# Rescheduling of the key/value phase: convolution square sums on TensorE against weight feeding and centred squares on ScalarE

A Trainium2 kernel in raw Bass, reviewed for correctness before it was run.

## The reference

~~~python
import math
import jax, jax.numpy as jnp
from jax import lax
import numpy as np
D_MODEL = 1024
BATCH = 1
SEQ = 512
DEPTH = 1
MEM_LEN = 256
CONV_CH = D_MODEL
CONV_K = 31
DIFF_HEADS = D_MODEL // 128
DIFF_HEAD_DIM = 64
DIFF_V_DIM = 2 * DIFF_HEAD_DIM
DIFF_WIDTH = DIFF_HEADS * DIFF_V_DIM
X_HEADS = 4
X_HEAD_DIM = D_MODEL // X_HEADS
X_WIDTH = X_HEADS * X_HEAD_DIM
N_BRANCH = 3
Q_BLOCK = 128
IN_SIZES = (
    2 * CONV_CH,
    CONV_CH,
    DIFF_WIDTH,
    DIFF_WIDTH,
    DIFF_WIDTH,
    DIFF_WIDTH,
    X_WIDTH,
    X_WIDTH,
    N_BRANCH * D_MODEL,
)
IN_COLS = sum(IN_SIZES)
IN_SPLITS = tuple(int(c) for c in np.cumsum(IN_SIZES)[:-1])
def rms_norm(x, g, eps=1e-6):
    xf = x.astype(jnp.float32)
    y = xf * lax.rsqrt(jnp.mean(xf * xf, axis=-1, keepdims=True) + eps)
    return (y * g.astype(jnp.float32)).astype(x.dtype)
def layer_norm(x, g, b, eps=1e-5):
    xf = x.astype(jnp.float32)
    mu = jnp.mean(xf, axis=-1, keepdims=True)
    xc = xf - mu
    y = xc * lax.rsqrt(jnp.mean(xc * xc, axis=-1, keepdims=True) + eps)
    return (y * g.astype(jnp.float32) + b.astype(jnp.float32)).astype(x.dtype)
def alibi_slopes(n_heads):
    return 2.0 ** (-8.0 * jnp.arange(1, n_heads + 1, dtype=jnp.float32) / n_heads)
def lambda_init_for(layer_idx):
    return 0.8 - 0.6 * math.exp(-0.3 * layer_idx)
def conformer_conv_branch(a_glu, gate, dw, dw_b, ln_g, ln_b, w_proj):
    a, b = jnp.split(a_glu, 2, axis=-1)
    u = a * jax.nn.sigmoid(b)
    u = lax.conv_general_dilated(
        u, dw[:, None, :], window_strides=(1,), padding=[(CONV_K - 1, 0)],
        dimension_numbers=("NWC", "WIO", "NWC"), feature_group_count=CONV_CH) + dw_b
    u = layer_norm(u, ln_g, ln_b)
    u = jax.nn.silu(u) * jax.nn.silu(gate)
    return u @ w_proj
def differential_attention_branch(q, k, v, gate, qn_g, kn_g, lq1, lk1, lq2, lk2,
                                  subln_g, w_proj, lambda_init):
    B, S = q.shape[0], q.shape[1]
    H, d = DIFF_HEADS, DIFF_HEAD_DIM
    nb = S // Q_BLOCK
    q = rms_norm(q.reshape(B, S, H, 2, d), qn_g)
    k = rms_norm(k.reshape(B, S, H, 2, d), kn_g)
    kt = k.transpose(0, 2, 3, 1, 4)
    vt = v.reshape(B, S, H, DIFF_V_DIM).transpose(0, 2, 1, 3)
    qb = q.reshape(B, nb, Q_BLOCK, H, 2, d).transpose(1, 0, 3, 4, 2, 5)
    lam = (jnp.exp(jnp.sum(lq1.astype(jnp.float32) * lk1.astype(jnp.float32)))
           - jnp.exp(jnp.sum(lq2.astype(jnp.float32) * lk2.astype(jnp.float32)))
           + lambda_init)
    slopes = alibi_slopes(H)
    scale = DIFF_HEAD_DIM ** -0.5
    kpos = jnp.arange(S)
    def one_block(args):
        qblk, t0 = args
        tpos = t0 + jnp.arange(Q_BLOCK)
        dist = (tpos[:, None] - kpos[None, :]).astype(jnp.float32)
        bias = -slopes[:, None, None] * dist
        s = jnp.einsum("bhmqd,bhmkd->bhmqk", qblk, kt).astype(jnp.float32) * scale
        s = s + bias[None, :, None]
        s = jnp.where(dist >= 0, s, -jnp.inf)
        p = jax.nn.softmax(s, axis=-1)
        a = (p[:, :, 0] - lam * p[:, :, 1]).astype(vt.dtype)
        return jnp.einsum("bhqk,bhkd->bhqd", a, vt)
    o = lax.map(one_block, (qb, jnp.arange(nb) * Q_BLOCK))
    o = o.transpose(1, 0, 3, 2, 4).reshape(B, S, H, DIFF_V_DIM)
    o = rms_norm(o, subln_g) * (1.0 - lambda_init)
    o = o.reshape(B, S, DIFF_WIDTH) * jax.nn.silu(gate)
    return o @ w_proj
def memory_cross_attention_branch(q, gate, mem_h, w_mem_kv, qn_g, kn_g, w_proj):
    B, S = q.shape[0], q.shape[1]
    M = mem_h.shape[1]
    k, v = jnp.split(mem_h @ w_mem_kv, 2, axis=-1)
    q = rms_norm(q.reshape(B, S, X_HEADS, X_HEAD_DIM), qn_g)
    k = rms_norm(k.reshape(B, M, X_HEADS, X_HEAD_DIM), kn_g)
    v = v.reshape(B, M, X_HEADS, X_HEAD_DIM)
    s = jnp.einsum("bshd,bmhd->bhsm", q, k).astype(jnp.float32) * (X_HEAD_DIM ** -0.5)
    p = jax.nn.softmax(s, axis=-1).astype(v.dtype)
    o = jnp.einsum("bhsm,bmhd->bshd", p, v).reshape(B, S, X_WIDTH) * jax.nn.silu(gate)
    return o @ w_proj
def first_inputs(seed: int = 0) -> dict:
    key = jax.random.key(seed)
    ks = jax.random.split(key, 24)
    f32 = jnp.float32
    L, D = DEPTH, D_MODEL
    def nrm(k, shape, scale):
        return jax.random.normal(k, shape, f32) * scale
    def gain(k, shape):
        return 1.0 + 0.05 * jax.random.normal(k, shape, f32)
    return {
        "x": jax.random.normal(ks[0], (BATCH, SEQ, D), f32),
        "mem": jax.random.normal(ks[1], (BATCH, MEM_LEN, D), f32),
        "norm_g": gain(ks[2], (L, D)),
        "mem_norm_g": gain(ks[3], (L, D)),
        "w_in": nrm(ks[4], (L, D, IN_COLS), D ** -0.5),
        "conv_dw": nrm(ks[5], (L, CONV_K, CONV_CH), CONV_K ** -0.5),
        "conv_dw_b": nrm(ks[6], (L, CONV_CH), 0.02),
        "conv_ln_g": gain(ks[7], (L, CONV_CH)),
        "conv_ln_b": nrm(ks[8], (L, CONV_CH), 0.02),
        "w_conv_proj": nrm(ks[9], (L, CONV_CH, D), CONV_CH ** -0.5),
        "diff_qn_g": gain(ks[10], (L, DIFF_HEAD_DIM)),
        "diff_kn_g": gain(ks[11], (L, DIFF_HEAD_DIM)),
        "lambda_q1": nrm(ks[12], (L, DIFF_HEAD_DIM), 0.1),
        "lambda_k1": nrm(ks[13], (L, DIFF_HEAD_DIM), 0.1),
        "lambda_q2": nrm(ks[14], (L, DIFF_HEAD_DIM), 0.1),
        "lambda_k2": nrm(ks[15], (L, DIFF_HEAD_DIM), 0.1),
        "diff_subln_g": gain(ks[16], (L, DIFF_V_DIM)),
        "w_diff_proj": nrm(ks[17], (L, DIFF_WIDTH, D), DIFF_WIDTH ** -0.5),
        "w_mem_kv": nrm(ks[18], (L, D, 2 * X_WIDTH), D ** -0.5),
        "x_qn_g": gain(ks[19], (L, X_HEAD_DIM)),
        "x_kn_g": gain(ks[20], (L, X_HEAD_DIM)),
        "w_x_proj": nrm(ks[21], (L, X_WIDTH, D), X_WIDTH ** -0.5),
        "w_out": nrm(ks[22], (L, D, D), D ** -0.5),
    }
def first_block(x, mem, norm_g, mem_norm_g, w_in, conv_dw, conv_dw_b, conv_ln_g, conv_ln_b,
              w_conv_proj, diff_qn_g, diff_kn_g, lambda_q1, lambda_k1, lambda_q2, lambda_k2,
              diff_subln_g, w_diff_proj, w_mem_kv, x_qn_g, x_kn_g, w_x_proj, w_out):
    B, S, D = x.shape
    for l in range(DEPTH):
        h = rms_norm(x, norm_g[l])
        mem_h = rms_norm(mem, mem_norm_g[l])
        (c_glu, c_gate, d_q, d_k, d_v, d_gate, x_q, x_gate, merge) = jnp.split(
            h @ w_in[l], IN_SPLITS, axis=-1)
        y_conv = conformer_conv_branch(c_glu, c_gate, conv_dw[l], conv_dw_b[l],
                                       conv_ln_g[l], conv_ln_b[l], w_conv_proj[l])
        y_diff = differential_attention_branch(
            d_q, d_k, d_v, d_gate, diff_qn_g[l], diff_kn_g[l], lambda_q1[l], lambda_k1[l],
            lambda_q2[l], lambda_k2[l], diff_subln_g[l], w_diff_proj[l], lambda_init_for(l))
        y_mem = memory_cross_attention_branch(x_q, x_gate, mem_h, w_mem_kv[l],
                                              x_qn_g[l], x_kn_g[l], w_x_proj[l])
        g = jax.nn.sigmoid(merge.reshape(B, S, N_BRANCH, D))
        y = g[:, :, 0] * y_conv + g[:, :, 1] * y_diff + g[:, :, 2] * y_mem
        x = x + y @ w_out[l]
    return x
MIX_A = D_MODEL // 2
MIX_B = D_MODEL - MIX_A
CHUNK = 128
A_GROUPS = 4
A_GROUP_DIM = MIX_A // A_GROUPS
B_HEAD_DIM = 64
B_HEADS = MIX_B // B_HEAD_DIM
LORA_W = 64
LORA_A = 64
LORA_G = 160
RWKV_COLS = 3 * MIX_B + LORA_W + LORA_A + LORA_G
IN_COLS_2 = 2 * MIX_A + RWKV_COLS
FFN_HIDDEN = ((8 * D_MODEL + 3 * 256 - 1) // (3 * 256)) * 256
ALPHA = (2 * DEPTH) ** 0.25
BETA = (8 * DEPTH) ** -0.25
LN_EPS = 1e-5
GN_EPS = 64e-5
def layer_norm_2(x, g, b, eps=LN_EPS):
    xf = x.astype(jnp.float32)
    mu = jnp.mean(xf, axis=-1, keepdims=True)
    var = jnp.mean(jnp.square(xf - mu), axis=-1, keepdims=True)
    y = (xf - mu) * lax.rsqrt(var + eps)
    return (y * g.astype(jnp.float32) + b.astype(jnp.float32)).astype(x.dtype)
def token_shift(p):
    return jnp.pad(p, ((0, 0), (1, 0), (0, 0)))[:, :-1]
def gmlp_spatial_gating(pu, pv, ln_g, ln_b, w_s, b_s):
    B, S, _ = pu.shape
    nc = S // CHUNK
    u = jax.nn.gelu(pu)
    v = layer_norm_2(jax.nn.gelu(pv), ln_g, ln_b)
    vc = v.reshape(B, nc, CHUNK, A_GROUPS, A_GROUP_DIM)
    mask = jnp.tril(jnp.ones((CHUNK, CHUNK), dtype=w_s.dtype))
    s = jnp.einsum('gts,bnsgd->bntgd', w_s * mask, vc) + b_s.T[None, None, :, :, None]
    return u * s.reshape(B, S, MIX_A)
def _rwkv7_step(S, inp):
    r, w, k, v, a, b = inp
    sa = jnp.einsum('bhij,bhj->bhi', S, a)
    S = S * w[:, :, None, :] + sa[..., None] * b[:, :, None, :] + v[..., None] * k[:, :, None, :]
    y = jnp.einsum('bhij,bhj->bhi', S, r)
    return S, y
def rwkv7_time_mix(p, mu, w0, w_up, a0, a_up, g_up, k_k, k_a, r_k, lnx_g, lnx_b):
    B, S, _ = p.shape
    p = p + (token_shift(p) - p) * mu
    r, k, v = p[..., :MIX_B], p[..., MIX_B:2 * MIX_B], p[..., 2 * MIX_B:3 * MIX_B]
    o = 3 * MIX_B
    wd = p[..., o:o + LORA_W]
    ad = p[..., o + LORA_W:o + LORA_W + LORA_A]
    gd = p[..., o + LORA_W + LORA_A:]
    f32 = jnp.float32
    wlog = -jax.nn.softplus(-(w0 + jnp.tanh(wd) @ w_up).astype(f32)) - 0.5
    decay = jnp.exp(-jnp.exp(wlog))
    a = jax.nn.sigmoid((a0 + ad @ a_up).astype(f32))
    g = jax.nn.sigmoid(gd) @ g_up
    rf, kf, vf = r.astype(f32), k.astype(f32), v.astype(f32)
    heads = lambda t: t.reshape(B, S, B_HEADS, B_HEAD_DIM)
    kk = heads(kf * k_k.astype(f32))
    kk = kk / jnp.maximum(jnp.sqrt(jnp.sum(kk * kk, axis=-1, keepdims=True)), 1e-12)
    kf = kf * (1.0 + (a - 1.0) * k_a.astype(f32))
    rh, kh, vh, wh, ah = heads(rf), heads(kf), heads(vf), heads(decay), heads(a)
    xs = tuple(jnp.swapaxes(t, 0, 1) for t in (rh, wh, kh, vh, -kk, kk * ah))
    S0 = jnp.zeros((B, B_HEADS, B_HEAD_DIM, B_HEAD_DIM), f32)
    _, y = lax.scan(_rwkv7_step, S0, xs)
    y = jnp.swapaxes(y, 0, 1)
    mu_y = jnp.mean(y, axis=-1, keepdims=True)
    var_y = jnp.mean(jnp.square(y - mu_y), axis=-1, keepdims=True)
    y = ((y - mu_y) * lax.rsqrt(var_y + GN_EPS)).reshape(B, S, MIX_B)
    y = y * lnx_g.astype(f32) + lnx_b.astype(f32)
    bonus = jnp.sum(rh * kh * r_k.astype(f32), axis=-1, keepdims=True) * vh
    y = y + bonus.reshape(B, S, MIX_B)
    return (y * g.astype(f32)).astype(p.dtype)
def second_inputs(seed: int = 0) -> dict:
    key = jax.random.key(seed)
    ks = jax.random.split(key, 32)
    L, D = DEPTH, D_MODEL
    f32 = jnp.float32
    nrm = lambda k, shape, s: jax.random.normal(k, shape, f32) * s
    return {
        "x": nrm(ks[0], (BATCH, SEQ, D), 1.0),
        "c": nrm(ks[1], (BATCH, D), 1.0),
        "emb_ln_g": 1.0 + nrm(ks[2], (D,), 0.05),
        "emb_ln_b": nrm(ks[3], (D,), 0.02),
        "w_ada": nrm(ks[4], (L, D, 6 * D), 0.5 * D ** -0.5),
        "b_ada": nrm(ks[5], (L, 6 * D), 0.02),
        "w_in": nrm(ks[6], (L, D, IN_COLS_2), D ** -0.5),
        "mu_shift": jax.random.uniform(ks[7], (L, RWKV_COLS), f32),
        "sg_ln_g": 1.0 + nrm(ks[8], (L, MIX_A), 0.05),
        "sg_ln_b": nrm(ks[9], (L, MIX_A), 0.02),
        "w_s": nrm(ks[10], (L, A_GROUPS, CHUNK, CHUNK), CHUNK ** -0.5),
        "b_s": 1.0 + nrm(ks[11], (L, A_GROUPS, CHUNK), 0.1),
        "w0": jax.random.uniform(ks[12], (L, MIX_B), f32, -6.0, 1.0),
        "w_up": nrm(ks[13], (L, LORA_W, MIX_B), LORA_W ** -0.5),
        "a0": nrm(ks[14], (L, MIX_B), 0.1),
        "a_up": nrm(ks[15], (L, LORA_A, MIX_B), LORA_A ** -0.5),
        "g_up": nrm(ks[16], (L, LORA_G, MIX_B), LORA_G ** -0.5),
        "k_k": 0.85 + nrm(ks[17], (L, MIX_B), 0.05),
        "k_a": 1.0 + nrm(ks[18], (L, MIX_B), 0.05),
        "r_k": nrm(ks[19], (L, B_HEADS, B_HEAD_DIM), 0.1),
        "lnx_g": 1.0 + nrm(ks[20], (L, MIX_B), 0.05),
        "lnx_b": nrm(ks[21], (L, MIX_B), 0.02),
        "w_out": nrm(ks[22], (L, D, D), BETA * D ** -0.5),
        "ln1_g": 1.0 + nrm(ks[23], (L, D), 0.05),
        "ln1_b": nrm(ks[24], (L, D), 0.02),
        "w_ffn_in": nrm(ks[25], (L, D, 2 * FFN_HIDDEN), D ** -0.5),
        "w_ffn_out": nrm(ks[26], (L, FFN_HIDDEN, D), BETA * FFN_HIDDEN ** -0.5),
        "ln2_g": 1.0 + nrm(ks[27], (L, D), 0.05),
        "ln2_b": nrm(ks[28], (L, D), 0.02),
    }
def second_block(x, c, emb_ln_g, emb_ln_b, w_ada, b_ada, w_in, mu_shift, sg_ln_g, sg_ln_b, w_s, b_s,
              w0, w_up, a0, a_up, g_up, k_k, k_a, r_k, lnx_g, lnx_b, w_out, ln1_g, ln1_b,
              w_ffn_in, w_ffn_out, ln2_g, ln2_b):
    x = layer_norm_2(x, emb_ln_g, emb_ln_b)
    cs = jax.nn.silu(c)
    for l in range(DEPTH):
        mod = cs @ w_ada[l] + b_ada[l]
        sh1, sc1, gt1, sh2, sc2, gt2 = [m[:, None, :] for m in jnp.split(mod, 6, axis=-1)]
        h = x * (1.0 + sc1) + sh1
        p = h @ w_in[l]
        y_a = gmlp_spatial_gating(p[..., :MIX_A], p[..., MIX_A:2 * MIX_A],
                                  sg_ln_g[l], sg_ln_b[l], w_s[l], b_s[l])
        y_b = rwkv7_time_mix(p[..., 2 * MIX_A:], mu_shift[l], w0[l], w_up[l], a0[l], a_up[l],
                             g_up[l], k_k[l], k_a[l], r_k[l], lnx_g[l], lnx_b[l])
        mix = jnp.concatenate([y_a, y_b], axis=-1) @ w_out[l]
        x = layer_norm_2(ALPHA * x + gt1 * mix, ln1_g[l], ln1_b[l])
        h = x * (1.0 + sc2) + sh2
        gu = h @ w_ffn_in[l]
        f = (jax.nn.silu(gu[..., :FFN_HIDDEN]) * gu[..., FFN_HIDDEN:]) @ w_ffn_out[l]
        x = layer_norm_2(ALPHA * x + gt2 * f, ln2_g[l], ln2_b[l])
    return x
def setup_inputs(seed=0):
    out = dict(first_inputs(seed))
    for name, value in second_inputs(seed + 1).items():
        if name != "x":
            out[name + "_2"] = value
    return out
def reference(
    x, mem, norm_g, mem_norm_g, w_in, conv_dw, conv_dw_b, conv_ln_g, conv_ln_b, w_conv_proj,
    diff_qn_g, diff_kn_g, lambda_q1, lambda_k1, lambda_q2, lambda_k2, diff_subln_g, w_diff_proj,
    w_mem_kv, x_qn_g, x_kn_g, w_x_proj, w_out, c_2, emb_ln_g_2, emb_ln_b_2, w_ada_2, b_ada_2,
    w_in_2, mu_shift_2, sg_ln_g_2, sg_ln_b_2, w_s_2, b_s_2, w0_2, w_up_2, a0_2, a_up_2, g_up_2,
    k_k_2, k_a_2, r_k_2, lnx_g_2, lnx_b_2, w_out_2, ln1_g_2, ln1_b_2, w_ffn_in_2, w_ffn_out_2,
    ln2_g_2, ln2_b_2,
):
    x = first_block(
        x, mem, norm_g, mem_norm_g, w_in, conv_dw, conv_dw_b, conv_ln_g, conv_ln_b, w_conv_proj,
        diff_qn_g, diff_kn_g, lambda_q1, lambda_k1, lambda_q2, lambda_k2, diff_subln_g,
        w_diff_proj, w_mem_kv, x_qn_g, x_kn_g, w_x_proj, w_out,
    )
    return second_block(
        x, c_2, emb_ln_g_2, emb_ln_b_2, w_ada_2, b_ada_2, w_in_2, mu_shift_2, sg_ln_g_2,
        sg_ln_b_2, w_s_2, b_s_2, w0_2, w_up_2, a0_2, a_up_2, g_up_2, k_k_2, k_a_2, r_k_2,
        lnx_g_2, lnx_b_2, w_out_2, ln1_g_2, ln1_b_2, w_ffn_in_2, w_ffn_out_2, ln2_g_2, ln2_b_2,
    )
_drawn_inputs = setup_inputs
def setup_inputs(seed=0):
    import zlib
    import numpy as np
    out = dict(_drawn_inputs(seed))
    spreads = {}
    factors = {'mem_norm_g': 8.0,
     'conv_dw_b': 7.106,
     'conv_ln_g': 5.176,
     'conv_ln_b': 31.511,
     'diff_qn_g': 4.538,
     'diff_kn_g': 4.833,
     'lambda_q1': 3.237,
     'lambda_q2': 200.0,
     'diff_subln_g': 4.407,
     'x_qn_g': 8.0,
     'x_kn_g': 8.0,
     'emb_ln_b_2': 2.793,
     'b_ada_2': 4.839,
     'sg_ln_g_2': 29.589,
     'sg_ln_b_2': 64.0,
     'b_s_2': 7.138,
     'w_up_2': 8.0,
     'a0_2': 8.0,
     'a_up_2': 3.065,
     'k_k_2': 182.474,
     'k_a_2': 8.0,
     'r_k_2': 3.428,
     'lnx_g_2': 28.423,
     'lnx_b_2': 64.0,
     'ln1_b_2': 2.82,
     'ln2_b_2': 2.905}
    for name, (base, spread) in spreads.items():
        noise = np.random.default_rng([zlib.crc32(name.encode()), seed]).standard_normal(out[name].shape)
        drawn = base * np.exp(spread * noise) if base else spread * noise
        out[name] = __import__('jax').numpy.asarray(drawn.astype(out[name].dtype))
    for name, factor in factors.items():
        out[name] = (out[name] * factor).astype(out[name].dtype)
    return out
~~~

## The kernel before

This version deadlocked:

~~~text
DeadlockException: Deadlock detected!
simulate(): machine quiescent with 58 timeline(s) still parked — deadlock:
  core 0 I-1183: parked on SemWait { wait: SyncWait { sync_type: semaphore, id: 113, ant_name: Some("product"), wait_mode: sem_ge_imm, wait_value: Some(47), wait_reg: None }, receive_overhead_ns: 8 }
  core 0 I-1185: parked on DeviceAcquire { device: Engine { engine: Activation, component: WAIT_STAGE }, role: OTHER, parts: DeviceParts { mask: 65535, mode: 0 } }
  core 0 I-344: parked on SemWait { wait: SyncWait { sync_type: semaphore, id: 112, ant_name: Some("weight_lo_pool"), wait_mode: sem_ge_imm, wait_value: Some(44), wait_reg: None }, receive_overhead_ns: 0 }
  core 0 I-3841: parked on SemWait { wait: SyncWait { sync_type: semaphore, id: 146, ant_name: Some("conv_r"), wait_mode: sem_ge_imm, wait_value: Some(1), wait_reg: None }, receive_overhead_ns: 7 }
  core 0 I-3842: parked on DeviceAcquire { device: Engine { engine: DVE, component: WAIT_STAGE }, role: OTHER, parts: DeviceParts { mask: 65535, mode: 0 } }
  core 0 I-3844: parked on DeviceAcquire { device: Engine { engine: DVE, component: WAIT_STAGE }, role: OTHER, parts: DeviceParts { mask: 65535, mode: 0 } }
  core 0 I-3846: parked on DeviceAcquire { device: Engine { engine: DVE, component: WAIT_STAGE }, role: OTHER, parts: DeviceParts { mask: 65535, mode: 0 } }
  core 0 I-3848: parked on DeviceAcquire { device: Engine { engine: DVE, component: WAIT_STAGE }, role: OTHER, parts: DeviceParts { mask: 65535, mode: 0 } }
[cut]
~~~

Parts that the change does not touch are left out, as marked.

~~~python
import itertools
import math
import numpy as np
import concourse.bass as bass
from concourse import mybir
FP32 = mybir.dt.float32
FP32R = mybir.dt.float32r
ACT = mybir.ActivationFunctionType
ALU = mybir.AluOpType
AX = mybir.AxisListType.X
P = 128
D = 1024
S = 512
M = 256
KT = D // P
TT = S // P
MT = M // P
CONV_K = 31
PAD = CONV_K - 1
HEADS = 8
HALF = 64
X_HEADS = 4
X_DIM = D // X_HEADS
LAMBDA_INIT = 0.8 - 0.6 * math.exp(-0.3 * 0)
MIX = D // 2
FW = MIX // P
FFN = ((8 * D + 3 * 256 - 1) // (3 * 256)) * 256
FT = FFN // P
ALPHA = 2 ** 0.25
CHUNK = 64
NC = S // CHUNK
UNIT = 1024
MASKED = -1e30
LOG2_SHIFT = 20
LN_EXP = "natural_log_exp_and_others"
RAW, SPLIT = 4, 3
LEAD = {1: 5, 2: 6}
DV_AT = {0: 0, 5: 1}
SHIFT_ORDER = (12, 13, 14, 0, 4, 1, 5, 8, 9, 2, 6, 10, 3, 7, 11)
OUT_FEEDS = (4, 8, 12)
HEAD_STEPS = {6: 2, 7: 2, 8: 2, 9: 2, 10: 2, 11: 2, 12: 2, 13: 2, 14: 2}
ROW_SPOT = {"emb": "even", "ln1": "odd", "ln2": "even", "sg": "sg"}
Y_AT_STEP = {8: (0, 1), 9: (2,), 10: (3,), 11: (4,), 12: (5,), 13: (6,)}
COLUMN_VECTORS = [
# ... lines 45 to 50 left out
COLUMN_AT = {}
# ... lines 52 to 55 left out
N_COLUMNS = _n
W_IN_AT = {"conv_a": 0, "conv_b": 1024, "conv_gate": 2048, "dq": 3072, "dk": 4096, "dv": 5120,
           "d_gate": 6144, "xq": 7168, "x_gate": 8192, "merge": 9216}
GATE_OF = {0: 0, 1: 2, 2: 1}
# ... lines 60 to 130 left out
TAKEN_BY = {"conv_b": "act", "conv_a": "dve", "conv_gate": "act", "merge": "act", "proj": "dve",
            "xq": "dve", "x_gate": "act", "dq": "dve", "dk": "dve", "d_gate": "act", "pu": "act",
            "ffn_g": "act", "ffn_u": "dve"}
TILES = {"xk": MT, "xv": MT, "dv": TT, "w_out": TT, "pv": TT, "w_out_2": TT, "ffn_out": TT}
# ... lines 135 to 204 left out
def build(nc, dram, out):
# ... lines 206 to 211 left out
    def signal(name, step=1):
        signals.append(Signal(nc.alloc_semaphore(name), step))
        return signals[-1]
    def chain(name):
        chains.append(Chain(nc.alloc_semaphore(name)))
# ... lines 217 to 235 left out
    Y_AT = usable.at
    H_AT = Y_AT + 16384
    B_AT = H_AT + 32768
    M_AT = B_AT + 32768
    END = nc.sbuf_usable_end
# ... lines 241 to 312 left out
    AR = here("AR", [P, FW, 2, S])
# ... lines 314 to 317 left out
    for n in range(2):
        LM0, LM1 = there(f"LM{n}a", [P, 2, TT, 3 * CHUNK]), here(f"LM{n}k", [P, 2, TT, 2 * CHUNK])
        V, Y, AL = here(f"V{n}", [P, 8, CHUNK]), here(f"Y{n}", [P, 8, CHUNK]), there(f"AL{n}", [P, 8, 2, CHUNK])
# ... lines 321 to 342 left out
    banks = [nc.alloc_psum_tensor(f"bank{n}", [P, 512], FP32) for n in range(8)]
# ... lines 344 to 463 left out
    def activate(act, o, i, func, bias=0.0, scale=1.0, accum=None):
        if func in (ACT.Exp, ACT.Ln) and table[0] != LN_EXP:
            act.preload_act_table_set(LN_EXP)
            table[0] = LN_EXP
# ... lines 468 to 475 left out
    def given_back(u):
        label = plan[u][0]
        if label[0] in TILES and label[0] != "ffn_out" and label[-1] == KT // 2 - 1:
            return product.at(*label[:-1], "tile", TILES[label[0]] - 1)
        return product.at(*label)
# ... lines 481 to 497 left out
    def feed_lo(dve, count=1):
        for _ in range(count):
            while progress["lo"] < len(plan):
# ... lines 501 to 503 left out
                if plan[u][2] == "A":
                    _, v, k = plan[u][0]
                    dve.wait_ge(*raw_loaded[u % RAW].at(u))
                    if v == 0 and k == 0:
                        dve.wait_ge(*silu_row_ready.at())
                    dve.scalar_tensor_tensor(out=slot, in0=slot, scalar=1.0, in1=silu_row[:, :], op0=ALU.mult, op1=ALU.mult,
                                             accum_out=mod[:, v, k:k + 1]).then_inc(*ada_done.up(u))
                    continue
                if u + 1 < len(plan) and plan[u + 1][0][0] == "ffn_out":
                    dve_scale(dve, u + 1)
                if u not in by_pool:
# ... lines 515 to 537 left out
    def pool_program(pool):
# ... lines 539 to 616 left out
        for part in range(2):
# ... lines 618 to 621 left out
            for n in range(6):
                done = pool.tensor_copy(levels[lanes, n, :], wide_levels[lanes, n, across])
                done.then_inc(*(masks_ready.up() if part == 1 and n == 5 else pool_own.up()))
        pool.wait_ge(*masks_ready.at())
        pool.wait_ge(*ws_loaded.at())
# ... lines 627 to 640 left out
    def feature_unit(pe, label, bank, rhs, width=S, mid=None, ready=None):
# ... lines 642 to 644 left out
        for k in range(KT):
            if ready:
                pe.wait_ge(*ready(k))
            done = mm3(pe, bank[:, 0:width], (hi[:, cut(k)], lo[:, cut(k)]), (rhs[0][:, k, 0:width], rhs[1][:, k, 0:width]),
                       k == 0, k == KT - 1)
            if k == KT // 2 - 1 and mid:
                mid()
        done.then_inc(*product.up(*label))
# ... lines 653 to 671 left out
            yield
    def token_rows(pe, label, out_banks, lhs, turn):
        last = KT // 2 - 1
        for t in range(TT):
            for pair in range(1, last + 1):
                if t == 0:
                    pe.wait_ge(*lo_ready(index[(*label, pair)]))
                hi, lo = parts[turn_of[index[(*label, pair)]] % SPLIT]
                for j in range(2):
                    k = 2 * pair + j
                    done = mm3(pe, out_banks[t], (lhs[0][:, k, cut(t)], lhs[1][:, k, cut(t)]),
                               (hi[:, cut(j, 512)], lo[:, cut(j, 512)]), False, k == KT - 1)
                if pair == last:
                    done.then_inc(*product.up(*label, "tile", t))
                elif t == TT - 1:
                    done.then_inc(*product.up(*label, pair))
            if t == 2:
                turn()
    def unit_bank(pe, label):
        return units.take(pe, label, taken[TAKEN_BY[label[0]]], *label)
    def turn_places(what):
        return mem_places if what == "mem" else side
    def turned_last(what, k):
        return k if what in ("x", "mem") else k | 1
    def turned_bank(what, g, k):
        return turn_places(what)[what, g, turned_last(what, k)][:, cut(k % 2, M)]
    def turned_columns(g):
        return cut(g, M)
    def pe_turn_pair(pe, what, tiles, g, pair):
        for k in (2 * pair, 2 * pair + 1):
            if k == 2 * pair or turned_last(what, k - 1) != k:
                last = turned_last(what, k)
                turn_places(what).take(pe, (what, g, last), turned_lo, what, g, last)
            for n in range(2):
                if k == 0:
                    pe.wait_ge(*row_ready.at(what, 2 * g + n))
                done = pe.transpose(turned_bank(what, g, k)[:, cut(n)], tiles[2 * g + n][:, cut(k)], ident[:, :])
            done.then_inc(*turned.up(what, g, k))
    def pe_turn_group(pe, what, tiles, g):
        for pair in range(KT // 2):
            pe_turn_pair(pe, what, tiles, g, pair)
    def pe_program(pe):
        pe.wait_ge(*consts.at())
        pe_turn_group(pe, "x", x_in, 0)
        pe_turn_group(pe, "x", x_in, 1)
        for n in range(KT - 1):
            feature_unit(pe, ("conv_b", n), unit_bank(pe, ("conv_b", n)), h_T,
                         ready=(lambda k: turned_lo.at("x", 1, k)) if n == 0 else None)
            feature_unit(pe, ("conv_a", n), unit_bank(pe, ("conv_a", n)), h_T)
            feature_unit(pe, ("conv_gate", n), unit_bank(pe, ("conv_gate", n)), h_T)
            if 2 <= n < 6:
                pe_turn_pair(pe, "mem", mem_in, 0, n - 2)
            feature_unit(pe, ("merge", 0, n), unit_bank(pe, ("merge", 0, n)), h_T,
                         mid=(lambda: pe_conv_mean(pe, n - 1)) if n else None)
        pe_last_tile(pe)
        pe_keys(pe)
        pe_cross(pe)
        pe_differential(pe)
        pe_first_out(pe)
        pe_second_in(pe)
        pe_rwkv(pe)
        pe_second_out(pe)
        pe_ffn(pe)
    def pe_conv_mean(pe, n):
        bank = stats.take(pe, "mean", conv_normed, KT - 1) if n == 0 else stats["mean"]
        pe.wait_ge(*conv_done.at(n))
        done = pe.matmul(bank, ones_all[:, :], conv[:, n, :], start=n == 0, stop=n == KT - 1)
        if n == KT - 1:
            done.then_inc(*conv_mean.up())
    def pe_conv_squares(pe, n):
        bank = square_places.take(pe, "conv_sq", conv_r) if n == 0 else square_places["conv_sq"]
        pe.wait_ge(*conv_sq.at(n))
        pe.matmul(bank, ones_all[:, :], sq_ring["conv", n], start=n == 0, stop=n == KT - 1).then_inc(*conv_summed.up(n))
    def pe_key_pair(pe, half, pair, out_banks):
        token_unit(pe, ("xk", half), pair, out_banks, mem_T, lambda t: key_places.take(pe, ("xk", half, t), key_rows, half, t))
    def pe_key_turn(pe, half):
        for t in range(MT):
            pe.wait_ge(*key_rows.at(half, t))
        for h in (2 * half, 2 * half + 1):
            key_places.take(pe, ("xk turned", h), norm_lo, "xk", h, 1)
            for c in range(2):
                for t in range(MT):
                    done = pe.transpose(key_turned_bank(h, c)[:, cut(t)], norm_ring["xk", half, t][:, cut(2 * (h % 2) + c)], ident[:, :])
            done.then_inc(*key_turned.up(h))
    def pe_last_tile(pe):
        n = KT - 1
        def at_merge():
            pe_conv_mean(pe, n - 1)
        feature_unit(pe, ("conv_b", n), unit_bank(pe, ("conv_b", n)), h_T)
        feature_unit(pe, ("conv_a", n), unit_bank(pe, ("conv_a", n)), h_T)
        pe.wait_ge(*turned_lo.at("mem", 0, KT - 1))
        out_banks = []
        for pair in range(KT // 2):
            pe_key_pair(pe, 0, pair, out_banks)
        feature_unit(pe, ("conv_gate", n), unit_bank(pe, ("conv_gate", n)), h_T)
        feature_unit(pe, ("merge", 0, n), unit_bank(pe, ("merge", 0, n)), h_T, mid=at_merge)
    def pe_keys(pe):
        out_banks = []
        for pair in range(KT // 2):
            pe_key_pair(pe, 1, pair, out_banks)
            if pair == 0:
                pe_key_turn(pe, 0)
            if pair == 2:
                pe_conv_mean(pe, KT - 1)
        for half in range(2):
            out_banks = []
            for pair in range(KT // 2):
                token_unit(pe, ("xv", half), pair, out_banks, mem_T, lambda t: value_places.take(pe, ("xv", half, t), v_lo, "x", half, t))
                if half == 0 and pair == 1:
                    pe_key_turn(pe, 1)
                for n in range(3 * pair, min(3 * pair + 3, KT)) if half == 0 else ():
                    pe_conv_squares(pe, n)
    def pe_cross_scores(pe, h, t):
        bank = side.take(pe, ("xs", h, t), expd, "x", h, t)
        if t == 0:
            pe.wait_ge(*norm_lo.at("xq", h, 1))
        for c in range(2):
            done = mm3(pe, bank[:, 0:M], (q_x[h % 2][0][:, c, cut(t)], q_x[h % 2][1][:, c, cut(t)]),
                       (k_x[0][:, 2 * h + c, :], k_x[1][:, 2 * h + c, :]), c == 0, c == 1)
        done.then_inc(*score.up("x", h, t))
    def pe_cross_turn(pe, h, t):
        bank = side.take(pe, ("xt", h, t), p_lo, "x", h, t)
        pe.wait_ge(*mixed.at("x", h, t))
        for j in range(MT):
            done = pe.transpose(bank[:, cut(j)], p_ring["x", h, t][:, cut(j)], ident[:, :])
        done.then_inc(*p_turned.up("x", h, t))
    def pe_cross_value(pe, h, c):
        bank = side.take(pe, ("xo", h, c), o_gated, "x", h, c)
        if c == 0:
            pe.wait_ge(*p_lo.at("x", h, TT - 1))
        cols = cut(2 * h + c)
        for j in range(MT):
            done = mm3(pe, bank, (v_x[0][:, j, cols], v_x[1][:, j, cols]), (p_T[0][:, j, :], p_T[1][:, j, :]), j == 0,
                       j == MT - 1)
        done.then_inc(*value.up("x", h, c))
    def pe_cross(pe):
        def first_scores():
            pe_cross_scores(pe, h - 1, 0)
            pe_cross_scores(pe, h - 1, 1)
        def first_turns():
            pe_cross_turn(pe, h - 1, 0)
            pe_cross_turn(pe, h - 1, 1)
        def query_sum():
            bank = stats.take(pe, ("xq", h), norm_r, "xq", h)
            for c in range(2):
                pe.wait_ge(*norm_sq.at("xq", h, c))
                done = pe.matmul(bank, ones_all[:, :], norm_ring_q["xq", h, c], start=c == 0, stop=c == 1)
            done.then_inc(*norm_sum.up("xq", h))
        def second_value():
            pe_cross_value(pe, h - 1, 1)
        for h in range(X_HEADS):
            if h == 1:
                for d in range(KT):
                    feature_unit(pe, ("proj", 0, d), unit_bank(pe, ("proj", 0, d)), branch,
                                 ready=(lambda k: branch_lo.at("conv", k)) if d == 0 else None)
                pe.wait_ge(*norm_lo.at("xk", X_HEADS - 1, 1))
                pe.wait_ge(*v_lo.at("x", 1, MT - 1))
            later = h > 0
            if h == 0:
                feature_unit(pe, ("x_gate", 0), unit_bank(pe, ("x_gate", 0)), h_T)
            feature_unit(pe, ("xq", 2 * h), unit_bank(pe, ("xq", 2 * h)), h_T, mid=first_scores if later else None)
            if later:
                pe_cross_scores(pe, h - 1, 2)
                pe_cross_scores(pe, h - 1, 3)
            feature_unit(pe, ("xq", 2 * h + 1), unit_bank(pe, ("xq", 2 * h + 1)), h_T, mid=first_turns if later else None)
            if later:
                pe_cross_turn(pe, h - 1, 2)
                pe_cross_turn(pe, h - 1, 3)
            if later:
                feature_unit(pe, ("x_gate", 2 * h), unit_bank(pe, ("x_gate", 2 * h)), h_T, mid=query_sum)
                pe_cross_value(pe, h - 1, 0)
            feature_unit(pe, ("x_gate", 2 * h + 1), unit_bank(pe, ("x_gate", 2 * h + 1)), h_T,
                         mid=second_value if later else query_sum)
        h = X_HEADS
        middle = {0: first_scores, 1: first_turns, 2: lambda: pe_cross_value(pe, h - 1, 0)}
        for step in range(KT + LEAD[1]):
            if step >= LEAD[1]:
                label = ("proj", 1, step - LEAD[1])
                feature_unit(pe, label, unit_bank(pe, label), branch,
                             ready=(lambda k: branch_lo.at("cross", k)) if step == LEAD[1] else None)
            if step < KT:
                label = ("merge", 1, step)
                feature_unit(pe, label, unit_bank(pe, label), h_T, mid=middle.get(step))
                if step == 0:
                    pe_cross_scores(pe, h - 1, 2)
                    pe_cross_scores(pe, h - 1, 3)
                if step == 1:
                    pe_cross_turn(pe, h - 1, 2)
                    pe_cross_turn(pe, h - 1, 3)
                if step == 2:
                    pe_cross_value(pe, h - 1, 1)
    def pe_diff_scores(pe, h, t):
        n = (t + 1) * P
        if t == 0:
            pe.wait_ge(*norm_lo.at("dq", h))
            pe.wait_ge(*norm_lo.at("dk", h))
        for m in range(2):
            bank, lanes = side.take(pe, ("ds", h, t, m), top, "d", h, t, m), head_rows(m)
            mm3(pe, bank[:, 0:n], (q_d[h % 2][0][lanes, cut(t)], q_d[h % 2][1][lanes, cut(t)]),
                (k_d[h % 2][0][lanes, 0:n], k_d[h % 2][1][lanes, 0:n]), True, True).then_inc(*score.up("d", h, t, m))
    def pe_diff_turn(pe, h, t):
        bank = side.take(pe, ("dt", h, t), p_lo, "d", h, t)
        pe.wait_ge(*mixed.at("d", h, t))
        for j in range(t + 1):
            done = pe.transpose(bank[:, cut(j)], s_ring["s", h, t, 0][:, cut(j)], ident[:, :])
        done.then_inc(*p_turned.up("d", h, t))
    def pe_diff_value(pe, h):
        bank = side.take(pe, ("do", h), o_normed, h)
        pe.wait_ge(*p_lo.at("d", h, TT - 1))
        if h % 4 == 0:
            pe.wait_ge(*v_lo.at("d", h // 4, TT - 1))
        for j in range(TT):
            done = mm3(pe, bank[:, j * P:S], (v_d[0][:, j, cut(h % 4)], v_d[1][:, j, cut(h % 4)]),
                       (a_T[0][:, j, j * P:S], a_T[1][:, j, j * P:S]), j == 0, j == TT - 1)
        done.then_inc(*value.up("d", h))
    def pe_diff_sum(pe, h):
        bank = stats.take(pe, ("do", h), o_r, h)
        pe.wait_ge(*o_sq.at(h))
        pe.matmul(bank, ones_all[:, :], o_ring[h], start=True, stop=True).then_inc(*o_sum.up(h))
    def pe_qk_sum(pe, what, h):
        bank = stats.take(pe, (what, h), norm_r, what, h)
# ... lines 893 to 1048 left out
    def pe_chunks(pe, f):
# ... lines 1050 to 1053 left out
        def matrices(source):
            pair = [wide.take(pe, ("LM", f, source, j), dve_c, f, "masked", source, j) for j in range(2)]
            for n in range(TT):
                for part in range(2):
                    for j in range(2):
                        heads, tok = head_rows(j), slice(n * P + part * CHUNK, n * P + (part + 1) * CHUNK)
                        lhs = Bw[f % 2][heads, tok] if source == 0 else k_T[heads, f, tok]
                        done = pe.matmul(pair[j][cut(part, CHUNK), cut(n)], lhs, AR[heads, f, :, tok], start=True, stop=True)
                        if n == TT - 1 and part == 1:
                            done.then_inc(*pe_c.up(f, "LM", source, j))
        matrices(0)
# ... lines 1065 to 1110 left out
        G, H = AL[:, :, 0, :], AL[:, :, 1, :]
# ... lines 1112 to 1115 left out
        for n in range(TT):
            for j in range(2):
                for part in range(2):
                    m, lanes, heads = TT * j + n, cut(part, CHUNK), head_rows(j)
                    done = pe.matmul(pair[part][heads, cut(n)], G[lanes, m, :], LM0[lanes, j, n, CHUNK:3 * CHUNK], start=True, stop=True)
                    if n == TT - 1 and j == 1:
                        done.then_inc(*pe_c.up(f, "QP", part))
        yield
        pair = [wide.take(pe, ("ZY", f, part), act_c, f, "y0", part) for part in range(2)]
        for first, second in (("BH", "KV"), ("HR", "VR")):
            for n in range(TT):
                for name in (first, second):
                    for j in range(2):
                        for part in range(2):
# ... lines 1130 to 1137 left out
                            else:
                                done = pe.matmul(o, V_tok[lanes, n, heads], masked(1, 1)(m, lanes), start=False, stop=True)
                            if n == TT - 1 and name == "VR" and j == 1:
                                done.then_inc(*pe_c.up(f, "ZY", part))
        yield
    def state_banks(f):
        return wide if f < 2 else half_places
    def pe_states(pe, f):
        P_T, Z = chunk_state[f % 2]
# ... lines 1147 to 1260 left out
        activate(act, o, log, ACT.Exp, scale=-0.5).then_inc(*got)
    def act_square_rows(act, what, t, source, loaded):
        act.wait_ge(*loaded.at())
        activate(act, junk[:, :], source[:, :], ACT.Square, accum=spot(what, "sq", t)).then_inc(*act_own.up())
        act.wait_ge(*act_own.last())
        act_root(act, spot(what, "r", t), spot(what, "sq", t), spot(what, "ln", t), 1.0 / D, EPS6, rooted.up(what, t))
    def act_turned(act, what, hi, gain, g, k):
        act.wait_ge(*turned.at(what, g, turned_last(what, k)))
        activate(act, hi[:, k, turned_columns(g)], turned_bank(what, g, k), ACT.Copy, scale=column(gain, k)).then_inc(
            *turned_hi.up(what, g, k))
    def act_take(act, label, o, func):
        act.wait_ge(*product.at(*label))
        activate(act, o, units[label], func).then_inc(*taken["act"].up(*label))
    def act_norm_root(act, what, h, bank, o, size, width=S):
        act.wait_ge(*norm_sum.at(what, h))
        act_root(act, o[:, 0:width], bank[:, 0:width], o[:, 0:width], 1.0 / size, EPS6, norm_r.up(what, h))
    def act_branch_hi(act, name, n, source, step):
        act.wait_ge(*step)
        act.activation(branch[0][:, n, :], source, ACT.Copy).then_inc(*branch_hi.up(name, n))
    def act_program(act):
        act.wait_ge(*consts.at())
        for t in range(TT):
            act_square_rows(act, "x", t, x_in[t], x_loaded[t])
        act.wait_ge(*columns_loaded.at())
        for g in range(2):
            for k in range(KT):
                act_turned(act, "x", h_T[0], "norm_g", g, k)
                if k == KT - 1 or g and k == KT // 2:
                    feed_hi(act)
        for n in range(KT - 1):
            feed_hi(act)
            act_take(act, ("conv_b", n), conv_gate_ring.take(act, n, taken["dve"], "conv_a", n), ACT.Sigmoid)
            feed_hi(act)
            act_take(act, ("conv_gate", n), conv_gates[:, n, :], ACT.Silu)
            feed_hi(act)
            if n:
                act_conv_out(act, n - 1)
            act_take(act, ("merge", 0, n), y_T[:, n, :], ACT.Sigmoid)
            feed_hi(act)
            if n == 0:
                for t in range(MT):
                    act_square_rows(act, "mem", t, mem_in[t], mem_loaded[t])
                act.wait_ge(*c_loaded.at())
                activate(act, silu_row[:, :], silu_row[:, :], ACT.Silu).then_inc(*silu_row_ready.up())
            if 2 <= n < 6:
                for k in (2 * n - 4, 2 * n - 3):
                    act_turned(act, "mem", mem_T[0], "mem_norm_g", 0, k)
        act_keys(act)
        act_cross(act)
        act_differential(act)
        act_first_out(act)
        act_second_in(act)
        act_rwkv(act)
        act_second_out(act)
        act_ffn(act)
    def act_conv_out(act, n):
        act.wait_ge(*conv_tapped.at(n))
        act.activation(conv[:, n, :], conv_places["conv", n], ACT.Copy).then_inc(*conv_done.up(n))
    def act_keys(act):
        def squares(half):
            for t in range(MT):
                o = norm_ring.take(act, ("xk", half, t), key_turned, 2 * half + 1)
                act.wait_ge(*product.at("xk", half, "tile", t))
                for m in range(2):
                    activate(act, o[:, cut(m, X_DIM)], key_places["xk", half, t][:, cut(m, X_DIM)], ACT.Square,
                             accum=spot("xk", half, "sq", n=4)[:, 2 * t + m:2 * t + m + 1]).then_inc(*act_own.up())
        def root(half):
            act.wait_ge(*act_own.last())
            act_root(act, spot("xk", half, "r", n=4), spot("xk", half, "sq", n=4), spot("xk", half, "ln", n=4), 1.0 / X_DIM, EPS6,
                     key_rooted.up(half))
        def key_hi(half):
            for h in (2 * half, 2 * half + 1):
                act.wait_ge(*key_turned.at(h))
                for c in range(2):
                    activate(act, k_x[0][:, 2 * h + c, :], key_turned_bank(h, c), ACT.Copy, scale=column("x_kn_g", c)).then_inc(
                        *norm_hi.up("xk", h, c))
        def centred_squares(n):
            o = sq_ring.take(act, ("conv", n), conv_summed, n)
            act.wait_ge(*conv_centred.at(n))
            act.activation(o, conv[:, n, :], ACT.Square).then_inc(*conv_sq.up(n))
        def silu(n):
            o = silu_ring.take(act, n, branch_lo, "conv", n)
            act.wait_ge(*conv_normed.at(n))
            activate(act, o, conv[:, n, :], ACT.Silu, bias=column("conv_ln_b", n), scale=column("conv_ln_g", n)).then_inc(
                *conv_silu.up(n))
            if n:
                act_branch_hi(act, "conv", n - 1, silu_ring[n - 1], conv_gated.at(n - 1))
        def values(half):
            for t in range(MT):
                act.wait_ge(*product.at("xv", half, "tile", t))
                act.activation(v_x[0][:, t, cut(half, 512)], value_places["xv", half, t], ACT.Copy).then_inc(*v_hi.up("x", half, t))
        n = KT - 1
        feed_hi(act)
        act_take(act, ("conv_b", n), conv_gate_ring.take(act, n, taken["dve"], "conv_a", n), ACT.Sigmoid)
        feed_hi(act)
        feed_hi(act)
        act_conv_out(act, n - 1)
        feed_hi(act)
        feed_hi(act)
        feed_hi(act)
        squares(0)
        root(0)
        act_take(act, ("conv_gate", n), conv_gates[:, n, :], ACT.Silu)
        feed_hi(act)
        act_take(act, ("merge", 0, n), y_T[:, n, :], ACT.Sigmoid)
        feed_hi(act)
        key_hi(0)
        feed_hi(act)
        act_conv_out(act, n)
        feed_hi(act)
        feed_hi(act)
        squares(1)
        root(1)
        feed_hi(act)
        for n in range(2):
            centred_squares(n)
        feed_hi(act)
        centred_squares(2)
        centred_squares(3)
        feed_hi(act)
        key_hi(1)
        centred_squares(4)
        centred_squares(5)
        feed_hi(act)
        centred_squares(6)
        feed_hi(act)
        centred_squares(7)
        r = conv_r_ring.take(act, 0, conv_normed, KT - 1)
        act.wait_ge(*conv_summed.at(KT - 1))
        act.wait_ge(*conv_centred.at(KT - 1))
        act_root(act, stats["mean"], square_places["conv_sq"], r, 1.0 / D, EPS5, conv_r.up())
        values(0)
        act.wait_ge(*norm_lo.at("xk", X_HEADS - 1, 1))
        for n in range(KT):
            silu(n)
            if n < 5:
                feed_hi(act)
        exp_table(act)
        values(1)
        act_branch_hi(act, "conv", KT - 1, silu_ring[KT - 1], conv_gated.at(KT - 1))
    def act_cross(act):
        def exps(h, t):
            o = p_ring.take(act, ("x", h, t), p_turned, "x", h, t)
            act.wait_ge(*top.at("x", h, t))
            activate(act, o[:, 0:M], side["xs", h, t][:, 0:M], ACT.Exp, bias=spot("x", h % 2, t, "top"),
                     accum=spot("x", h % 2, t, "sum")).then_inc(*expd.up("x", h, t))
        def turns(h, t):
            if t == 0 and h > 0:
                act.wait_ge(*value.at("x", h - 1, 1))
            act.wait_ge(*p_turned.at("x", h, t))
            act.activation(p_T[0][:, :, cut(t)], grid(side["xt", h, t][:, 0:M]), ACT.Copy).then_inc(*p_hi.up("x", h, t))
        def squares(h):
            for c in range(2):
                o = norm_ring_q.take(act, ("xq", h, c), norm_lo, "xq", h, c)
                act.wait_ge(*product.at("xq", 2 * h + c))
                act.activation(o, units["xq", 2 * h + c], ACT.Square).then_inc(*norm_sq.up("xq", h, c))
        def query_hi(h):
            for c in range(2):
                if h > 1 and c == 0:
                    act.wait_ge(*score.at("x", h - 2, TT - 1))
                act.wait_ge(*taken["dve"].at("xq", 2 * h + c))
                act.activation(q_x[h % 2][0][:, c, :], norm_ring_q["xq", h, c], ACT.Copy).then_inc(*norm_hi.up("xq", h, c))
        def gate(h, c):
            n = 2 * h + c
            act_take(act, ("x_gate", n), x_gate_ring.take(act, n, branch_lo, "cross", n), ACT.Silu)
        def gated_hi(h, c):
            n = 2 * h + c
            if n == 0:
                act.wait_ge(*product.at("proj", 0, KT - 1))
            act_branch_hi(act, "cross", n, x_gate_ring[n], o_gated.at("x", h, c))
        for h in range(X_HEADS):
            later = h > 0
            if h == 1:
                feed_hi(act, KT)
            if later:
                exps(h - 1, 0)
                exps(h - 1, 1)
            feed_hi(act)
            if later:
                exps(h - 1, 2)
                exps(h - 1, 3)
                turns(h - 1, 0)
                turns(h - 1, 1)
            if h == 0:
                gate(h, 0)
                feed_hi(act)
            feed_hi(act)
            squares(h)
            if later:
                turns(h - 1, 2)
                turns(h - 1, 3)
            act_norm_root(act, "xq", h, stats["xq", h], norm_ring_q["xq", h, 0], X_DIM)
            query_hi(h)
            if later:
                feed_hi(act)
                gate(h, 0)
            if later:
                gated_hi(h - 1, 0)
            feed_hi(act)
            gate(h, 1)
            if later:
                gated_hi(h - 1, 1)
        h = X_HEADS
        for step in range(KT + LEAD[1]):
            if step == 0:
                exps(h - 1, 0)
                exps(h - 1, 1)
            if step >= LEAD[1]:
                feed_hi(act)
            if step < KT:
                feed_hi(act)
                label = ("merge", 1, step)
                act_take(act, label, merge_ring.take(act, step, y_added, 1, step), ACT.Sigmoid)
            if step == 0:
                exps(h - 1, 2)
                exps(h - 1, 3)
            if step == 1:
                for t in range(TT):
                    turns(h - 1, t)
            if step == 2:
                gated_hi(h - 1, 0)
                gated_hi(h - 1, 1)
    def act_differential(act):
        def exps(h, t):
            n = (t + 1) * P
            act.wait_ge(*tops_ready.at(h, t))
            for m in range(2):
                s = s_ring["s", h, t, m][:, 0:n]
                activate(act, s, s, ACT.Exp, bias=spot("d", h % 2, t, "minus", n=2)[:, m:m + 1],
                         accum=spot("d", h % 2, t, "sum", n=2)[:, m:m + 1]).then_inc(*expd.up("d", h, t, m))
        def turns(h, t):
            if t == 0 and h > 0:
                act.wait_ge(*value.at("d", h - 1))
            act.wait_ge(*p_turned.at("d", h, t))
            act.activation(a_T[0][:, 0:t + 1, cut(t)], grid(side["dt", h, t][:, 0:(t + 1) * P]), ACT.Copy).then_inc(
                *p_hi.up("d", h, t))
        def square(what, h):
# ... lines 1498 to 1518 left out
        for h in range(HEADS):
# ... lines 1520 to 1539 left out
            if h in DV_AT:
                half = DV_AT[h]
                feed_hi(act, KT // 2)
                for t in range(TT):
                    act.wait_ge(*product.at("dv", half, "tile", t))
                    if half and t == 0:
                        act.wait_ge(*value.at("d", 3))
                    act.activation(v_d[0][:, t, :], side["dv", half, t], ACT.Copy).then_inc(*v_hi.up("d", half, t))
# ... lines 1548 to 1702 left out
    def act_tokens(act, f):
        LM0, AL = work[f % 2][0], work[f % 2][5]
        by_head = "p (n j c) -> p n j c"
        for n in range(4):
            act.wait_ge(*pe_f.at(f, "tok", n))
            if n == 0 and f > 1:
                act.wait_ge(*pe_c.at(f - 2, "ZY", 1))
            bank = feature_banks(f)["tok", f, n]
# ... lines 1711 to 1719 left out
    def act_chunks(act, f):
        LM0, LM1, X, Y, V, AL = work[f % 2]
        P_T, Z = chunk_state[f % 2]
# ... lines 1723 to 1741 left out
        for part in range(2):
            act.wait_ge(*pe_c.at(f, "ZY", part))
            if part == 0 and f > 1:
                act.wait_ge(*pe_s.at(f - 2, "later"))
            act.activation(by_part(Z, part), grid(wide["ZY", f, part][:, 0:4 * CHUNK], CHUNK), ACT.Copy).then_inc(
# ... lines 1747 to 1831 left out
    def dve_program(dve):
# ... lines 1833 to 1835 left out
        for g in range(2):
            for k in range(KT):
                dve_turned(dve, "x", h_T, "norm_g", g, k)
                if k == KT - 1 or g and k == KT // 2:
                    feed_lo(dve)
        for n in range(KT):
# ... lines 1842 to 1857 left out
    def dve_taps(dve, n):
# ... lines 1859 to 1866 left out
        for j in range(1, CONV_K):
# ... lines 1868 to 1870 left out
            if j in (7, 15, 23):
                feed_lo(dve)
            if n == KT - 1 and j == 20:
                dve_key_rows(dve, 0)
            if j == 24 and 2 <= n < 6:
                for k in (2 * n - 4, 2 * n - 3):
                    dve_turned(dve, "mem", mem_T, "mem_norm_g", 0, k)
# ... lines 1878 to 2019 left out
    def dve_differential(dve):
        minus_lam, q_gain, o_gain = lam[:, 5:6], lam[:, 6:7], lam[:, 7:8]
        def tops(h, t):
            n = (t + 1) * P
            found = spot("d", h % 2, t, "top", n=2)
            for m in range(2):
                freed = p_turned if m == 0 else mixed
                s = s_ring.take(dve, ("s", h, t, m), freed, "d", h, t)
                dve.wait_ge(*score.at("d", h, t, m))
                if t == 0 and m == 0:
                    dve.wait_ge(*bias_ready.at(h))
                dve.tensor_tensor_reduce(out=s[:, 0:n], in0=side["ds", h, t, m][:, 0:n], in1=bias[h % 2][:, S - n:S], scale=1.0,
# ... lines 2032 to 2303 left out
    def dve_chunks(dve, f):
        LM0, LM1, X, Y, V, AL = work[f % 2]
        P_T, Z = chunk_state[f % 2]
        last_w = spot("last_w", f, n=NC)
        def masks(source):
            for j in range(2):
                dve.wait_ge(*pe_c.at(f, "LM", source, j))
                if source == 0 and j == 0 and f > 1:
                    dve.wait_ge(*pe_c.at(f - 2, "ZY", 1))
                mult(dve, (LM0, LM1)[source][:, j, :, 0:2 * CHUNK], grid(wide["LM", f, source, j]), spread(mask[:, :], TT)).then_inc(
# ... lines 2314 to 2350 left out
    def dve_states(dve, f):
        P_T, Z = chunk_state[f % 2]
# ... lines 2353 to 2411 left out
    def dve_ffn(dve):
# ... lines 2413 to 2429 left out
        for t in range(TT):
            for half in range(2):
                dve_last_residual(dve, t, half)
                if t and half == 0:
                    dve_last_rows(dve, t - 1)
            dve_last_centred(dve, t)
# ... lines 2436 to 2505 left out
def kernel(**inputs):
# ... lines 2507 to 2525 left out
    for name, a in arrays.items():
        dram[name] = nc.dram_tensor("in_" + name, a.shape, FP32, kind="ExternalInput").ap()
    out = nc.dram_tensor("out", (S, D), FP32, kind="ExternalOutput").ap()
# ... lines 2529 to 2532 left out
~~~

## The change

While TensorE forms the memory values, it also sums the centred convolution squares for the layer norm. The change runs those sums one weight pair later, after pairs 1, 2 and 3 of `("xv", 0)`, so that ScalarE has the squares ready in time. On ScalarE one `feed_hi` is dropped before `squares(1)`, and `centred_squares(7)` moves ahead of the last feed before the root. ScalarE then never waits for a value product that itself waits for a square ScalarE has yet to make.

~~~diff
--- before.py
+++ after.py
@@ -778,9 +778,9 @@
             for pair in range(KT // 2):
                 token_unit(pe, ("xv", half), pair, out_banks, mem_T, lambda t: value_places.take(pe, ("xv", half, t), v_lo, "x", half, t))
                 if half == 0 and pair == 1:
                     pe_key_turn(pe, 1)
-                for n in range(3 * pair, min(3 * pair + 3, KT)) if half == 0 else ():
+                for n in range(3 * pair - 3, min(3 * pair, KT)) if half == 0 and pair else ():
                     pe_conv_squares(pe, n)
     def pe_cross_scores(pe, h, t):
         bank = side.take(pe, ("xs", h, t), expd, "x", h, t)
         if t == 0:
@@ -1367,9 +1367,8 @@
         key_hi(0)
         feed_hi(act)
         act_conv_out(act, n)
         feed_hi(act)
-        feed_hi(act)
         squares(1)
         root(1)
         feed_hi(act)
         for n in range(2):
@@ -1382,10 +1381,10 @@
         centred_squares(4)
         centred_squares(5)
         feed_hi(act)
         centred_squares(6)
+        centred_squares(7)
         feed_hi(act)
-        centred_squares(7)
         r = conv_r_ring.take(act, 0, conv_normed, KT - 1)
         act.wait_ge(*conv_summed.at(KT - 1))
         act.wait_ge(*conv_centred.at(KT - 1))
         act_root(act, stats["mean"], square_places["conv_sq"], r, 1.0 / D, EPS5, conv_r.up())
~~~

## The check

The check is the build for the chip, then a run in the instruction-level simulator with its race detector on. The run must end, and the outputs must be finite and agree with the reference within bounds. The ways it can end:

A. it passes
B. a data race: two accesses to the same memory (SBUF, PSUM or DRAM) that nothing orders, a PSUM bank conflict among them
C. a semaphore race: a wait that different increments can meet, or an increment or clear that is not ordered with a wait and can change what the wait sees
D. deadlock or hang: instructions wait on each other for ever, whether the build finds the cycle, the simulator stops, or the run times out
E. NaN or inf turns up in an output or on the way
F. wrong values: finite, but they differ from the reference by more than the check allows
G. a read of memory that was never written or still holds another tile's data, or an access out of bounds
H. the build refuses the kernel: no space, an operand or instruction that the hardware rules do not allow, or a check of the builder such as low-precision accumulation
I. the chip stops the program with an error

## The review, before the run

**The old cycle.** Weight units without the ada units, in PE order: 0–27 are conv tiles 0–6. Then come 28 conv_b7, 29 conv_a7, 30–33 xk0, 34 conv_gate7, 35 merge7, 36–39 xk1, 40–43 xv0, 44–47 xv1 and 48 x_gate0. Write Fn for the feed of unit n. With `SPLIT = 3`, Fn waits for the product of unit n−3.

`product` reaches 28 after the loop, 37 after merge7, 42 after xk1 and 47 at xv0's last tile. ScalarE makes 3 feeds in the turn phase and 28 in the loop, so `act_keys` starts at F31. The old feed before `centred_squares(7)` was F46, which waits for unit 43, value 47. That is the parked wait I-1183. TensorE needed `conv_sq.at(7)` after pair 2, before pair 3 could produce 47. The count agrees with the report.

**New ScalarE order.**
- F40 (unit 37), then `squares(1)` and `root(1)`.
- F41 (38), c0, c1.
- F42 (39), c2, c3.
- F43 (40), `key_hi(1)`, c4, c5.
- F44 (41), c6, c7.
- F45 (42), then the root.

**New TensorE order.**
- Pair 0 uses unit 40.
- Pair 1 uses unit 41, then `pe_key_turn(pe, 1)`, then sums 0–2.
- Pair 2 uses unit 42, then sums 3–5.
- Pair 3 uses unit 43, then sums 6–7.

`range(3 * pair - 3, min(3 * pair, KT))` covers 0..7 once, so `start` and `stop` are each seen once.

**Cycle search.** Pair 1 needs F41, which precedes c0. Pair 2 needs F42, which precedes c2. Pair 3 needs F43, which precedes c4. F44 and F45 wait for pairs 1 and 2, and neither of those pairs follows a sum that ScalarE has yet to feed.

The depth of `sq_ring` is not visible. With depth 1, c4 waits for sum 3 after pair 2, which needs only F42 and c3. With depth 2, c7 waits for sum 5, which needs only c5. Both close.

`key_hi(1)` needs the turn after pair 1. That turn needs `key_rows(1, t)`, which needs `root(1)`, issued before c0. The sums moving behind the turn therefore add no loop between these two engines.

**Feed total.** `act_keys` now makes F31–F50: 20 feeds for units 28–47. `act_cross` then starts at F51, which waits for x_gate0 just before `gate(h, 0)`. `feed_hi(act, KT)` at h == 1 waits for exactly proj 0..7. The old text was one ahead here, so the removal restores the alignment. The five feeds under `if n < 5` make up the local lag.

**After the root.** `values(0)` waits for xv0's tiles, which are finished by then. F47 after `silu(1)` waits for xv1's pair 0, and F50 after `silu(4)` for pair 3. xv1 needs only F44–F47. Each demand comes one silu later than before, so it is milder.

**Races.** `centred_squares(7)` still takes its slot through `sq_ring.take(..., conv_summed, n)` and waits for `conv_centred.at(n)`. The root still waits for `conv_summed.at(KT - 1)` and `conv_centred.at(KT - 1)`, so the mean and square banks are quiet. The Trainium skill's PSUM page makes two engines in one bank and quadrant an error; the change adds no unordered pair there. `squares(1)` waits for a later product than the removed feed did.

**Semaphores.** `conv_sq`, `conv_summed` and `product` keep one producer each and ascending order.

**Numerics.** The same operands are summed in the same order.

**Least trust.** The VectorE text between the taps and `conv_r` is hidden. If it takes a low part or an ada unit that depends on F45 before `conv_centred.at(7)`, the later feed would close a new cycle. The wait `weight_lo_pool >= 44` fits unit 46 with only three units outside the pool, probably the priming ones. An ada unit before unit i needs roughly the low part of i−3 or i−4, which leaves slack. Code after `conv_r` was also not reached by the failing run, and the bank sharing of `square_places` and `key_places` is not shown.

Chances: A 0.68, B 0.06, C 0.02, D 0.14, E 0.02, F 0.04, G 0.02, H 0.01, I 0.01.

Forecast: A

## The result

The version passed the check.

## Why

**The earlier stop, in code order.** ScalarE had `centred_squares(6)`, then a `feed_hi(act)`, then `centred_squares(7)`. TensorE had pair 2 of `("xv", 0)`, then `pe_conv_squares(pe, 7)`, then pair 3.

Counting 3 feeds in the turn phase and 28 in the loop makes that feed number 46 (F46). With `SPLIT = 3` it reuses the turn of unit 43, the last pair of `("xv", 0)`. The products run 28 after the loop, 37 after the last merge and 42 after `("xk", 1)`. Pairs 0 to 2 give 45, and the two tiles give 46 and 47. The report's wait of 47 on `product` fits exactly.

So ScalarE waited in F46 for pair 3. TensorE stood before pair 3, waiting for the square that ScalarE makes after F46. TensorE's own parked line lies in the cut. VectorE's wait on `conv_r` follows from the same stop, since the root comes after `centred_squares(7)`.

**Why this cycle is gone.** By count, either reordering alone opens it.
- With `centred_squares(7)` first, no feed stands between squares 6 and 7.
- With `range(3 * pair - 3, min(3 * pair, KT))`, pair 3 precedes sums 6 and 7.

Neither half was run alone.

**The dropped feed.** It matters further on. The old `act_keys` made 21 feeds, F31 to F51. In `act_cross` at h == 0, F52, F53 and F54 would precede `squares(h)`. F54 needs the product of unit 51, `("x_gate", 1)`. That unit has `mid=second_value if later else query_sum`, and `query_sum` waits for `norm_sq`, which `squares(0)` raises after F54. This would be a second cycle.

With 20 feeds, the feed before `squares(h)` is F53, which needs the product of `("xq", 1)`, made before `query_sum`. F54 then comes after `query_hi(h)`. Keeping the feed would have moved the deadlock there (by count; not run).

**The other feeds.** F41 to F43 serve pairs 1 to 3 and precede c0, c2 and c4. F44 and F45 wait for pairs 1 and 2. No pair follows a sum whose square lies behind a feed that needs that pair.

**Sums.** The new range gives 0–2, 3–5 and 6–7, each index once, so `start=n == 0` and `stop=n == KT - 1` still frame one group. Without `min(3 * pair, KT)` the last trip would ask for square 8, which nothing makes.

**Root.** `conv_summed.at(KT - 1)` and `conv_centred.at(KT - 1)` stand before `act_root`, so the square bank is complete when it is read.

**Not settled.** The depth of `sq_ring` is not shown; by count no cycle appears at depths 1 and 2. The bodies of `feed_hi` and most of VectorE are left out. In the failing run VectorE had reached `conv_r` with F45 already done, while F45 now comes after square 7. Only the pass shows that nothing needed it earlier.

## On a chip

The pass leaves open how close the ScalarE functions on the chip come to the bounds: the ScalarE page of the Trainium skill gives them per-function error budgets and says to measure where a kernel needs better. Nothing shown is a chip run, so speed and the chip's numbers are not known.

## The review in hindsight

The forecast was right. The step that decided it was numbering the feeds and tying F46 to the printed 47: "That is the parked wait I-1183." With the numbering confirmed by a tool message, the search over F41 to F45 against pairs 0 to 3 had a firm base.

There is one real gap. The review wrote "The old text was one ahead here, so the removal restores the alignment" and stopped there. Carried through the three feeds before `squares(0)`, the same numbers show that the extra feed would have put F54 before `squares(0)`. F54 needs `("x_gate", 1)`, whose `query_sum` waits for those squares. By count, the dropped line therefore avoids a second deadlock that the failing run never reached.

The stated doubt about VectorE before `conv_r` was fair. The earlier report eased it only in part: VectorE was parked on `conv_r`, but with F45 already done, which the new order makes only after square 7. The chance of 0.14 for D fits code that could not be seen.

## What to carry to other kernels

When an in-order engine both feeds a ring and makes data that another engine needs, number its feeds and write beside each the product it waits for. Check the numbering against a parked wait value if a report gives one. After breaking one cycle, carry the count on into the next phase: one feed too many can close a second cycle that the first stop kept out of sight.
